# A change to a kernel

A Trainium2 kernel in raw Bass. Each change is traced through the code before it is run; then its result is given, and at the end why.

## The inputs

From the reference program:

~~~python
D_MODEL = 1024
BATCH = 1
SEQ = 512
DEPTH = 1
MLA_HEADS = 4
MLA_Q_RANK = 384
MLA_KV_RANK = 256
MLA_NOPE = 128
MLA_ROPE = 64
MLA_V = 128
ROPE_THETA = 10000.0
ATTN_BLOCK = 128
GLA_HEADS = 4
GLA_DK = 64
GLA_DV = 128
GLA_GATE_RANK = 16
GLA_GATE_NORM = 16.0
GLA_CHUNK = 64
MIX_WIDTH = MLA_HEADS * MLA_V + GLA_HEADS * GLA_DV
IN_SIZES = (MLA_Q_RANK, MLA_KV_RANK, MLA_ROPE,
            GLA_HEADS * GLA_DK, GLA_HEADS * GLA_DK, GLA_HEADS * GLA_DV,
            GLA_GATE_RANK, GLA_GATE_RANK, GLA_HEADS * GLA_DV)
IN_WIDTH = sum(IN_SIZES)
PEER_HEADS = 8
PEER_NKEYS = 128
PEER_EXPERTS = PEER_NKEYS * PEER_NKEYS
PEER_DKEY = 256
PEER_TOPK = 16
PEER_BLOCK = 128
NORM_EPS = 1e-6
kernel_name = 'hymba_mla_gla_peer_adaln_encoder'
_drawn_inputs = setup_inputs
def setup_inputs(seed: int = 0) -> dict:
    key = jax.random.key(seed)
    ks = jax.random.split(key, 32)
    L, D = DEPTH, D_MODEL
    nrm = lambda k, shape, fan: jax.random.normal(k, shape, jnp.float32) * (fan ** -0.5)
    gain = lambda k, shape: 1.0 + 0.05 * jax.random.normal(k, shape, jnp.float32)
    x = jax.random.normal(ks[0], (BATCH, SEQ, D), jnp.float32)
    c = jax.random.normal(ks[1], (BATCH, D), jnp.float32)
    offsets = jax.random.randint(ks[2], (BATCH, 1), 0, 1024, dtype=jnp.int32)
    positions = jnp.arange(SEQ, dtype=jnp.int32)[None, :] + offsets
    return {
        'x': x,
        'c': c,
        'positions': positions,
        'w_ada': 0.5 * nrm(ks[3], (L, D, 6 * D), D),
        'b_ada': 0.01 * jax.random.normal(ks[4], (L, 6 * D), jnp.float32),
        'g_pre_mix': gain(ks[5], (L, D)),
        'g_post_mix': gain(ks[6], (L, D)),
        'w_in': nrm(ks[7], (L, D, IN_WIDTH), D),
        'g_q_latent': gain(ks[8], (L, MLA_Q_RANK)),
        'w_q_up': nrm(ks[9], (L, MLA_Q_RANK, MLA_HEADS * (MLA_NOPE + MLA_ROPE)), MLA_Q_RANK),
        'g_kv_latent': gain(ks[10], (L, MLA_KV_RANK)),
        'w_kv_up': nrm(ks[11], (L, MLA_KV_RANK, MLA_HEADS * (MLA_NOPE + MLA_V)), MLA_KV_RANK),
        'w_gate_fwd': nrm(ks[12], (L, GLA_GATE_RANK, GLA_HEADS * GLA_DK), GLA_GATE_RANK),
        'b_gate_fwd': 0.1 * jax.random.normal(ks[13], (L, GLA_HEADS * GLA_DK), jnp.float32),
        'w_gate_bwd': nrm(ks[14], (L, GLA_GATE_RANK, GLA_HEADS * GLA_DK), GLA_GATE_RANK),
        'b_gate_bwd': 0.1 * jax.random.normal(ks[15], (L, GLA_HEADS * GLA_DK), jnp.float32),
        'g_gla_norm': gain(ks[16], (L, GLA_DV)),
        'w_out': nrm(ks[17], (L, MIX_WIDTH, D), MIX_WIDTH),
        'g_pre_ffn': gain(ks[18], (L, D)),
        'g_post_ffn': gain(ks[19], (L, D)),
        'w_peer_q': nrm(ks[20], (L, D, PEER_HEADS * PEER_DKEY), D),
        'sub_keys_1': nrm(ks[21], (L, PEER_NKEYS, PEER_DKEY // 2), PEER_DKEY // 2),
        'sub_keys_2': nrm(ks[22], (L, PEER_NKEYS, PEER_DKEY // 2), PEER_DKEY // 2),
        'expert_u': nrm(ks[23], (L, PEER_EXPERTS, D), D),
        'expert_v': nrm(ks[24], (L, PEER_EXPERTS, D), D),
    }
def setup_inputs(seed=0):
    import zlib
    import numpy as np
    out = dict(_drawn_inputs(seed))
    spreads = {}
    factors = {'g_q_latent': 4.312, 'g_post_ffn': 3.942}
    for name, (base, spread) in spreads.items():
        noise = np.random.default_rng([zlib.crc32(name.encode()), seed]).standard_normal(out[name].shape)
        drawn = base * np.exp(spread * noise) if base else spread * noise
        out[name] = __import__('jax').numpy.asarray(drawn.astype(out[name].dtype))
    for name, factor in factors.items():
        out[name] = (out[name] * factor).astype(out[name].dtype)
    return out
~~~

## The kernel

This version passes the check below. Parts that the changes do not touch are left out, as marked.

~~~python
import concourse.bass as bass
from concourse import mybir
from contextlib import ExitStack
P = 128
D, SEQ = 1024, 512
KD, NT = D // P, SEQ // P
Q_RANK, KV_RANK = 384, 256
MLA_H, NOPE, ROPE, DV = 4, 128, 64, 128
GLA_H, DK, CHUNK = 4, 64, 64
NCH = SEQ // CHUNK
GATE_RANK, GATE_NORM = 16, 16.0
PH, NKEYS, DKEY, TOPK = 8, 128, 256, 16
# ... lines 13 to 23 left out
N_MOD = 6 * KD
COL_B = 0
COL_GPM, COL_GQM, COL_GPF, COL_GQF = N_MOD, N_MOD + 8, N_MOD + 16, N_MOD + 24
COL_GQL = N_MOD + 32
COL_GKVL = COL_GQL + 3
COL_BG = COL_GKVL + 2
# ... lines 30 to 42 stand in the diff
O_CONST = O_COLS + NCOLS + (NCOLS & 1)
O_KEYS = O_CONST + NCONST
O_X = 1280
O_SMALL = O_X + NT * D
O_UP = 5600
O_W = O_UP + 5120
O_ADA = O_W + 8 * 1024
O_H1T = O_ADA + 8192
O_LAT = O_H1T + KD * SEQ
# ... lines 52 to 54 left out
O_R = O_KG + 2 * SEQ
O_VG = O_R + 4 * SEQ
O_GL = O_VG + 4 * SEQ
O_E = O_GL + SEQ
# ... lines 59 to 64 stand in the diff
O_FOUT = O_W
O_BC = O_H1T
O_SLOTS = [(O_ADA if b < 4 else O_LAT) + (b % 4) * 2 * D for b in range(NB)]
O_JUNK = O_LAT + 4 * 2 * D
O_H2 = O_GL
O_H2T = O_H2 + NT * D
# ... lines 71 to 77 stand in the diff
    ctx = ExitStack()
    with ctx:
        A = ctx.enter_context(nc.sbuf_tensor("arena", [P, SBUF_WORDS], f32))
        ps = ctx.enter_context(nc.psum_tensor("ps", [P, 8, 512], f32))
        def sem(name):
            return ctx.enter_context(nc.semaphore(name))
        def at(off, *shape):
            n = 1
            for s in shape:
                n *= s
            v = A[:, off:off + n]
            if len(shape) == 2:
                return v.rearrange("p (a b) -> p a b", a=shape[0])
            if len(shape) == 3:
                return v.rearrange("p (a b c) -> p a b c", a=shape[0], b=shape[1])
            return v
        cols = at(O_COLS, NCOLS)
        const = at(O_CONST, NCONST)
        ident, ones = const[:, K_ID:K_ID + P], const[:, K_ONES:K_ONES + P]
        tri = const[:, K_TRI:K_TRI + 2 * CHUNK].rearrange("p (d i) -> p d i", d=2)
        scan_keep = const[:, K_SCAN:K_SCAN + SEQ]
        iota = const[:, K_IOTA:K_IOTA + TOPK]
        keys = at(O_KEYS, 2, NKEYS)
        X = at(O_X, NT, D)
        small = at(O_SMALL, 224)
        mod = small[:, 0:N_MOD]
        ss, sd, rstd = small[:, 48:52], small[:, 52:56], small[:, 56:60]
# ... lines 105 to 107 left out
        smax = small[:, 160:176]
        eps = cols[:, COL_EPS:COL_EPS + 1]
        cact = at(O_E, D)
        craw = at(O_TAB, D)
# ... lines 112 to 124 stand in the diff
        tmp = at(O_TMP, 2, SEQ)
# ... lines 126 to 134 stand in the diff
        soft = at(O_W + 6144, 4, SEQ)
        qdec = at(O_H1T, 2, GLA_H, SEQ)
        kinv = at(O_ADA + 4096, 4, SEQ)
        kdecT = at(O_ADA + 6144, 4, SEQ)
        gtmp = at(O_END, 3, SEQ)
        kdec = at(O_ADA, 4, 2, 512)
        state = at(O_E, 4, 7 * 256)
        att = [at(O_QG, GLA_H, 512), at(O_LAT, GLA_H, 512)]
        gsq = at(O_TMP, 2, SEQ)
        grs = at(O_END, 2, SEQ)
        diag8 = at(O_E, 8, 512)
        bcast = at(O_BC, 4, D)
        wout = at(O_W, KD, D)
        h2, h2T = at(O_H2, NT, D), at(O_H2T, KD, SEQ)
        junk = at(O_JUNK, 1, D)
        yacc, ring = at(O_YACC, NT, D), [at(o, 2 * D) for o in O_SLOTS]
        wpq, qT = at(O_WQ, KD, DKEY), at(O_QT, 2, SEQ)
        fout = at(O_FOUT, NT, D)
# ... lines 153 to 168 left out
        etop = small_buf(NT * TOPK).rearrange("p (a b) -> p a b", a=NT)
        gates = small_buf(NT * TOPK).rearrange("p (a b) -> p a b", a=NT)
        adot = small_buf(NT * TOPK).rearrange("p (a b) -> p a b", a=NT)
        agelu = small_buf(NT * TOPK).rearrange("p (a b) -> p a b", a=NT)
# ... lines 173 to 188 stand in the diff
                                               sem("gate_exp"))
        vg_done, vg_evac = sem("vg_done"), sem("vg_evac")
        upq_done, up_act, up_dve = sem("upq_done"), sem("up_act"), sem("up_dve")
        s_done, max_ready, exp_done, prob_ready = (sem("s_done"), sem("max_ready"), sem("exp_done"),
# ... lines 193 to 217 left out
        def linker(eng, own):
            count = {}
            def tell(ins, s=own):
                count[s.name] = count.get(s.name, 0) + 1
                ins.then_inc(s, 1)
            def link(ins, s=own):
                tell(ins, s)
                eng.wait_ge(s, count[s.name])
            return tell, link
        def hold(eng, s, value):
# ... lines 228 to 262 stand in the diff
                load_win(n)
            sp.wait_ge(vg_done, NT)
            sp.wait_ge(kdec_ready, 8)
            sp.wait_ge(qdec_ready, 8)
            sp.dma_start(wout, wout_d).then_inc(wout_in, 16)
            sp.wait_ge(mix_ready, GLA_H)
            sp.dma_start(wpq, wpq_d[0]).then_inc(wpq_in, 16)
            with sp.Fori(1, PH) as h:
                sp.wait_ge(query_done, h * 2)
                sp.dma_start(wpq, wpq_d[bass.ds(h, 1)].rearrange("o p k n -> p (o k) n")).then_inc(wpq_in, 16)
            for t in range(NT):
                sp.wait_ge(out_ready, t + 1)
                sp.dma_start(out_d[t * P:(t + 1) * P, :], fout[:, t]).then_inc(out_written, 16)
            sp.wait_ge(out_written, 16 * NT)
        @block.gpsimd
        def _(pool):
            g = nc.gpsimd
            _, link = linker(pool, pool_step)
            for n in range(24):
                if n >= 4:
                    pool.wait_ge(ada_used, 2 * (n - 3))
                g.dma_start(ada[:, n % 4], ada_d[:, n, :, :]).then_inc(ada_in[n % 4], 16)
# ... lines 285 to 321 left out
            fetch(0)
            with pool.Fori(1, PH) as h:
                fetch(h)
        @block.scalar
# ... lines 326 to 363 stand in the diff
                act.wait_ge(z_read, i + 1)
                link(a.activation(soft[:, i], gate[:, i], ACT.Abs))
                link(a.activation(soft[:, i], soft[:, i], ACT.Exp, scale=-1.0))
                tell(a.activation(soft[:, i], soft[:, i], ACT.Ln, bias=1.0), gate_exp)
            for t in range(NT):
                act.wait_ge(vg_done, t + 1)
# ... lines 370 to 378 stand in the diff
                if i >= 1:
                    act.wait_ge(qdec_ready, 2 * i)
                    act.wait_ge(kdec_ready, 2 * i)
                tell(a.activation(gtmp[:, 0], gate[:, i], ACT.Exp, scale=1.0 / GATE_NORM), decay_dve)
                tell(a.activation(gtmp[:, 1], gate[:, i], ACT.Exp, scale=-1.0 / GATE_NORM), decay_ready)
                act.wait_ge(sums_ready, 2 * i + 2)
                tell(a.activation(gtmp[:, 2], tmp[:, i % 2], ACT.Exp, scale=1.0 / GATE_NORM), decay_ready)
                link(a.activation(edge[:, i], gate[:, i][:, (CHUNK - 1 if i < 2 else 0)::CHUNK], ACT.Exp,
                                  scale=1.0 / GATE_NORM), decay_dve)
            scale = (NOPE + ROPE) ** -0.5
            for n in range(16 + 2):
                if n < 16:
# ... lines 391 to 393 left out
                    tell(a.activation(prob[:, n % 4], ps[:, n % 4], ACT.Exp, scale=scale,
                                      bias=nmax[:, n:n + 1], accum_out=rsum[:, n:n + 1]), exp_done)
# ... lines 396 to 427 left out
            def square_y(t):
                act.wait_ge(y_done, t + 1)
                b0 = 2 * (t % 2)
                link(a.activation(junk[:, 0].rearrange("p (a b) -> p a b", a=2), ps[:, b0:b0 + 2], ACT.Square,
                                  accum_out=ss[:, t:t + 1]))
# ... lines 433 to 450 left out
            def copy_query(h, half):
# ... lines 452 to 454 left out
                a.activation(qT[:, half], ps[:, 4 + half], ACT.Copy).then_inc(query_evac, 1)
            def exp_top(h, t):
                act.wait_ge(topk_done, 4 * h + t + 1)
                a.activation(etop[:, t], tops[:, t], ACT.Exp, bias=nmx[:, t:t + 1],
                             accum_out=tsum[:, t:t + 1]).then_inc(topk_exp, 1)
            def pair(h, t, q):
# ... lines 461 to 467 left out
                for s in (2 * q, 2 * q + 1):
                    a.activation(wexp[:, t, s:s + 1], agelu[:, t, s:s + 1], ACT.Copy,
                                 scale=gates[:, t, s:s + 1]).then_inc(weight_done, 1)
                for s in (2 * q, 2 * q + 1):
# ... lines 472 to 475 left out
                    a.activation(dg[:, s % 4], ident, ACT.Copy,
                                 scale=wexp[:, t, s:s + 1]).then_inc(diag_ready, 1)
            def weigh(h, more):
                for t in range(NT):
                    for q in range(TOPK // 2):
                        first = isinstance(h, int) and h == 0 and t == 0
# ... lines 482 to 493 left out
            def last_tiles():
# ... lines 495 to 497 left out
                for half in range(2):
                    act.wait_ge(query_done, half + 1)
                    a.activation(qT[:, half, 2 * P:], ps[:, 4 + half, 2 * P:], ACT.Copy).then_inc(query_evac, 1)
            def square_sums(t):
                act.wait_ge(y_taken, NT * (PH - 1) + t + 1)
                link(a.activation(junk[:, 0], yacc[:, t], ACT.Square, accum_out=ss[:, t:t + 1]))
                link(a.activation(sd[:, t:t + 1], ss[:, t:t + 1], ACT.Sqrt, scale=1.0 / D, bias=eps),
# ... lines 505 to 517 left out
            with act.Fori(1, PH - 1) as h:
                weigh(h, True)
            weigh(PH - 1, False)
            square_sums(3)
# ... lines 522 to 559 stand in the diff
                pe.wait_ge(win_in[i % 8], 16 * (i // 8 + 1))
                w = wring[:, i % 8].rearrange("p (k m) -> p k m", k=2)
                for t in range(NT):
                    for kk in range(2):
                        k = 2 * j + kk
                        last = mm(ps[:, 4 + t], h1T[:, k, t * P:(t + 1) * P], w[:, kk], start=(k == 0),
                                  stop=(k == KD - 1), skip_group_check=True)
                    if j == 3:
                        last.then_inc(vg_done, 1)
            for u in range(16):
                if u == 0:
                    pe.wait_ge(lat_ready, 3)
# ... lines 572 to 581 stand in the diff
                    for k in range(2):
                        last = mm(ps[:, u % 4], wkvup[:, k, (u - 8) * P:(u - 7) * P], latT[:, 3 + k],
                                  start=(k == 0), stop=(k == 1))
                else:
                    for k in range(2):
                        last = mm(ps[:, u % 4], latT[:, 3 + k, (u - 12) * P:(u - 11) * P], wkvup[:, k, 512:1024],
                                  start=(k == 0), stop=(k == 1))
                last.then_inc(upq_done, 1)
            def scores(n):
# ... lines 591 to 596 left out
                mm(ps[:, n % 4], qn[:, h, q * P:(q + 1) * P], kn[:, h], start=True, stop=False)
                mm(ps[:, n % 4], qr[r:r + 64, h // 2, q * P:(q + 1) * P], krope[r:r + 64],
                   start=False, stop=True).then_inc(s_done, 1)
            def values(h):
                pe.wait_ge(pt_evac, 4 * h + 4)
                if h:
                    pe.wait_ge(o_evac, h)
# ... lines 604 to 610 stand in the diff
                scores(n)
            for n in range(16):
                pe.wait_ge(prob_ready, n + 1)
                if n >= 2:
                    pe.wait_ge(pt_evac, n - 1)
                for k in range(NT):
                    last = nc.tensor.transpose(ps[:, 4 + n % 2, k * P:(k + 1) * P],
                                               prob[:, n % 4, k * P:(k + 1) * P], ident)
                last.then_inc(pt_done, 1)
# ... lines 620 to 626 left out
            for i in range(4):
                for t in range(NT):
                    last = nc.tensor.transpose(ps[:, i, t * P:(t + 1) * P], kdecT[:, i, t * P:(t + 1) * P], ident)
                last.then_inc(kd_done, 1)
            for i in range(4):
# ... lines 632 to 641 left out
                for c in range(7):
                    cc = c if d == 0 else 7 - c
                    last = mm(ps[:, b0 + c // 2, (c % 2) * 256:(c % 2 + 1) * 256],
                              kdec[:, i, cc % 2, (cc // 2) * P:(cc // 2 + 1) * P],
                              vg[:, cc // 2, p * 256:(p + 1) * 256], start=True, stop=True)
                last.then_inc(ds_done, 1)
# ... lines 648 to 650 left out
            for d in range(2):
                for h in range(GLA_H):
                    i = d * 2 + h // 2
                    n = d * GLA_H + h
                    for t in range(NT):
                        for par in range(2):
                            k0 = t * P + par * 64
                            last = mm(ps[par * 64:par * 64 + 64, 4 + n // 2,
                                         (n % 2) * 256 + t * 64:(n % 2) * 256 + t * 64 + 64],
                                      kinv[:, i, k0:k0 + 64], qdec[:, d, h, k0:k0 + 64], start=True, stop=True)
                    last.then_inc(att_done, 1)
# ... lines 662 to 664 left out
            for h in range(GLA_H):
                p = h // 2
                for t in range(NT):
# ... lines 668 to 677 left out
                    for j, (o0, n, lhs, rhs) in enumerate(todo):
                        last = mm(ps[:, h, t * P + o0:t * P + o0 + n], lhs, rhs, start=(j == 0),
                                  stop=(j == len(todo) - 1), skip_group_check=True)
                last.then_inc(og_done, 1)
            for h in range(GLA_H):
                pe.wait_ge(gsq_ready, h + 1)
                mm(ps[:, 4 + h], ones, gsq[:, h % 2], start=True, stop=True).then_inc(gss_done, 1)
            for u in range(8):
                pe.wait_ge(diag_cols, u + 1)
                pe.wait_ge(gsd_ready, u % 4 + 1) if u < 4 else pe.wait_ge(bc_evac, u - 3)
                mm(ps[:, 4 + u % 4], ones, diag8[:, u], start=True, stop=True).then_inc(bc_done, 1)
# ... lines 689 to 691 left out
            def project_out(t):
# ... lines 693 to 699 left out
                last.then_inc(y_done, 1)
            def transpose_h2(t):
# ... lines 702 to 708 left out
                last.then_inc(h2T_done, 1)
            def first_head(t0, t1):
                pe.wait_ge(h2T_evac, 2 * t1)
                for half in range(2):
                    for k in range(KD):
                        last = mm(ps[:, 4 + half, t0 * P:t1 * P], wpq[:, k, half * P:(half + 1) * P],
                                  h2T[:, k, t0 * P:t1 * P], start=(k == 0), stop=(k == KD - 1))
                    if t0 == 2:
                        last.then_inc(query_done, 1)
                if t0 < 2:
                    last.then_inc(first_query, 1)
# ... lines 720 to 727 left out
            def tile_scores(t):
                for half in range(2):
                    c0 = (t % 2) * 256 + half * P
                    last = mm(ps[:, 6 + t // 2, c0:c0 + P], qT[:, half, t * P:(t + 1) * P], keys[:, half],
                              start=True, stop=True)
                last.then_inc(scores_done, 1)
            def query(h, half):
# ... lines 735 to 738 left out
                for k in range(KD):
                    last = mm(ps[:, 4 + half], wpq[:, k, half * P:(half + 1) * P], h2T[:, k],
                              start=(k == 0), stop=(k == KD - 1))
                last.then_inc(query_done, 1)
# ... lines 743 to 748 left out
            def expert_sums(h, t, s0=0, s1=TOPK):
                for s in range(s0, s1):
# ... lines 751 to 754 left out
                    for half in range(2):
                        last = mm(ps[:, 2 * (t % 2) + half], dg[:, s % 4],
                                  ring[(t * TOPK + s) % NB][:, D + half * 512:D + (half + 1) * 512],
                                  start=(s == 0), stop=(s == TOPK - 1))
                    last.then_inc(slot_summed, 1)
# ... lines 760 to 792 left out
                expert_head(h, True)
            expert_head(PH - 1, False)
        @block.vector
# ... lines 796 to 802 stand in the diff
            for k, (buf, quarter) in enumerate(((turn, 0.25), (ang, 0.0))):
                link(v.tensor_scalar(red, ang, 1.0 / TWO_PI, quarter, ALU.mult, ALU.add))
                link(v.tensor_scalar(red, red, ROUND, ROUND, ALU.add, ALU.subtract))
                src = ang
                for part in (PI_A, PI_B, PI_C):
                    link(v.scalar_tensor_tensor(out=buf, in0=red, scalar=-part, in1=src, op0=ALU.mult, op1=ALU.add))
# ... lines 809 to 847 stand in the diff
                link(v.reciprocal(tmp[:, j], tmp[:, j]))
                for k in range(k0, k1):
                    dve.wait_ge(proj_act, k + 1)
                    tell(v.tensor_tensor(latT[:, k], latT[:, k], tmp[:, j], ALU.mult), lat_ready)
            reduce_mods(16, 24)
            dve.wait_ge(ada_used, N_MOD)
            rest = slice(2 * KD, N_MOD)
            link(v.tensor_tensor(mod[:, rest], mod[:, rest], cols[:, rest], ALU.add))
            link(v.tensor_tensor(mod[:, GT1:GT1 + KD], mod[:, GT1:GT1 + KD], cols[:, COL_GQM:COL_GQM + KD], ALU.mult))
            link(v.scalar_tensor_tensor(out=mod[:, SC2:SC2 + KD], in0=mod[:, SC2:SC2 + KD], scalar=1.0,
                                        in1=cols[:, COL_GPF:COL_GPF + KD], op0=ALU.add, op1=ALU.mult))
            link(v.tensor_tensor(mod[:, GT2:GT2 + KD], mod[:, GT2:GT2 + KD], cols[:, COL_GQF:COL_GQF + KD], ALU.mult),
                 mods_ready)
            for i in range(4):
                dve.wait_ge(z_done, i + 1)
                tell(v.tensor_scalar(gate[:, i], ps[:, 4 + i], cols[:, COL_BG + i:COL_BG + i + 1], None, ALU.add),
                     z_read)
            for i in range(4):
                dve.wait_ge(gate_exp, i + 1)
# ... lines 867 to 873 stand in the diff
                if i >= 2:
                    dve.wait_ge(decay_ready, 2 * (i - 1))
                gc = gate[:, i].rearrange("p (c j) -> p c j", c=NCH)
                at_end = CHUNK - 1 if i < 2 else 0
                link(v.tensor_tensor(tmp[:, i % 2].rearrange("p (c j) -> p c j", c=NCH),
                                     gc[:, :, at_end:at_end + 1].to_broadcast([P, NCH, CHUNK]), gc, ALU.subtract),
                     sums_ready)
            def decayed_queries(i):
                dve.wait_ge(decay_dve, 2 * i + 2)
                for hh in range(2):
                    rows = slice(64 * hh, 64 * hh + 64)
# ... lines 885 to 891 stand in the diff
                    dve.wait_ge(s_done, n + 1)
                    link(v.reduce_max(smax[:, n:n + 1], ps[:, n % 4], AX.X))
                    link(v.tensor_scalar(nmax[:, n:n + 1], smax[:, n:n + 1], -scale, None, ALU.mult), max_ready)
                m = n - 1
                if 0 <= m < 16:
                    dve.wait_ge(exp_done, m + 1)
                    link(v.reciprocal(rinv[:, m:m + 1], rsum[:, m:m + 1]))
                    tell(v.tensor_scalar(prob[:, m % 4], prob[:, m % 4], rinv[:, m:m + 1], None, ALU.mult),
# ... lines 900 to 905 left out
            for i in range(4):
                dve.wait_ge(kd_done, i + 1)
                tell(v.tensor_copy(kdec[64:P, i, 1], ps[64:P, i]), kd_dve)
            for i in range(4):
                dve.wait_ge(ds_done, i + 1)
                b0 = 4 if i % 2 == 0 else 0
                for c in range(7):
                    add = ps[:, b0 + c // 2, (c % 2) * 256:(c % 2 + 1) * 256]
# ... lines 914 to 922 left out
            for n in range(8):
                d, h = n // GLA_H, n % GLA_H
                dve.wait_ge(att_done, (n | 1) + 1)
                for par in range(2):
                    rows = slice(64 * par, 64 * par + 64)
# ... lines 928 to 960 left out
            def topk_stage(h, t, k):
                step = [2 * k]
                def link(ins, alone=False):
                    step[0] += 1
                    ins.then_inc(topk_step, 1)
                    value = (4 * h + t) * (2 * STAGES - 1) + step[0]
                    if alone:
                        hold(dve, topk_step, value)
                    else:
                        dve.wait_ge(topk_step, value)
# ... lines 971 to 1016 left out
                else:
                    link(v.scalar_tensor_tensor(out=eidx[:, t], in0=sel[:, 0], scalar=float(NKEYS), in1=sel[:, 1],
                                                op0=ALU.mult, op1=ALU.add))
                    v.tensor_scalar(nmx[:, t:t + 1], tops[:, t, 0:1], -1.0, None, ALU.mult).then_inc(topk_done, 1)
            def finish_gates(h, t):
                dve.wait_ge(topk_exp, 4 * h + t + 1)
                v.reciprocal(tinv[:, t:t + 1], tsum[:, t:t + 1]).then_inc(tinv_done, 1)
                dve.wait_ge(tinv_done, 4 * h + t + 1)
                v.tensor_scalar(gates[:, t], etop[:, t], tinv[:, t:t + 1], None, ALU.mult).then_inc(gates_ready, 1)
            def take_sums(h, t):
# ... lines 1027 to 1033 left out
                else:
                    v.tensor_tensor(y, y, sums, ALU.add).then_inc(y_taken, 1)
            def dot(h, t, s):
                b = (t * TOPK + s) % NB
                dve.wait_ge(rows_in[b], 16 * (h * (GROUP // NB) + (t * TOPK + s) // NB + 1))
                v.tensor_tensor_reduce(out=ring[b][:, 0:D], in0=ring[b][:, 0:D], in1=h2[:, t], scale=1.0,
                                       scalar=0.0, op0=ALU.mult, op1=ALU.add,
                                       accum_out=adot[:, t, s:s + 1]).then_inc(dots_done, 1)
# ... lines 1042 to 1093 left out
def kernel(x, c, positions, w_ada, b_ada, g_pre_mix, g_post_mix, w_in, g_q_latent, w_q_up,
           g_kv_latent, w_kv_up, w_gate_fwd, b_gate_fwd, w_gate_bwd, b_gate_bwd, g_gla_norm,
           w_out, g_pre_ffn, g_post_ffn, w_peer_q, sub_keys_1, sub_keys_2, expert_u, expert_v):
    import numpy as np
# ... lines 1098 to 1100 left out
    f = np.float32
    def feature_cols(vec):
        return np.asarray(vec).reshape(-1, P).T
    def k_major(w, n):
        return np.asarray(w).reshape(-1, P, w.shape[-1]).transpose(1, 0, 2)
    p = np.arange(P)
    inv = np.float64(THETA) ** (-(p % 32) / 32.0)
    sign = np.where(p % 64 < 32, -1.0, 1.0)
    own = np.stack([inv, sign, np.full(P, EPS)], 1).astype(f)
    j, i = (p % 64)[:, None], np.arange(CHUNK)[None]
    const = np.concatenate([np.eye(P), np.ones((P, P)), j <= i, j >= i,
# ... lines 1112 to 1141 stand in the diff
    wgate = np.zeros((2 * GATE_RANK, 2, 2, P), f)
    wgate[:GATE_RANK, 0] = np.asarray(w_gate_fwd)[0].reshape(GATE_RANK, 2, P)
    wgate[GATE_RANK:, 1] = np.asarray(w_gate_bwd)[0].reshape(GATE_RANK, 2, P)
    wpq = np.asarray(w_peer_q)[0].reshape(KD, P, PH, DKEY).transpose(2, 1, 0, 3)
# ... lines 1146 to 1152 stand in the diff
    aps = [nc.dram_tensor(f"in_{k}", a.shape, mb.dt.from_np(a.dtype), kind="ExternalInput").ap()
           for k, a in ins.items()]
    out = nc.dram_tensor("out_y", (SEQ, D), mb.dt.float32, kind="ExternalOutput").ap()
    build(nc, *aps, out)
    r = run_bass_kernel_spmd(nc, [{f"in_{k}": a for k, a in ins.items()}], core_ids=[0])
    return r.results[0]["out_y"].reshape(1, SEQ, D)
~~~

## The check

Each version is built for the chip and then run in the instruction-level simulator with its race detector on. The run must end, and the outputs must be finite and agree with the reference within bounds. A version can fail by a data race, a semaphore race, a deadlock, NaN or inf, wrong values, a read of memory that it has not written, or a refusal by the build. The simulator fills memory that was never written with NaN and refuses most reads of bytes that still belong to an earlier tile. The race detector takes semaphore waits and drains, with what follows from them, as order. Queue order serves between TensorE's matmuls and transposes, except in the row-tile case below; on another engine it does not order a compute instruction's write after an earlier compute instruction's read, whatever the distance. It also counts as data races, when nothing orders them, two engines on one PSUM bank and 32-partition quadrant, reads included; two matmuls from different row tiles of one tiling mode into one bank and quadrant; and two Pool instructions in which different Q7 cores both read or both write the same 16 partitions, the cores being counted from each operand's start partition. A wait on an engine's compute instruction covers its earlier compute instructions. Most reads of SBUF or PSUM bytes last written under another tensor's name are refused, padding included.

## Change 1, to the kernel above

~~~diff
--- before.py
+++ after.py
@@ -30,13 +30,13 @@
 COL_GGLA = COL_BG + 4
 COL_INV, COL_SIGN, COL_EPS = COL_GGLA + 1, COL_GGLA + 2, COL_GGLA + 3
 NCOLS = COL_EPS + 1
-SC1, SH1, GT1, SC2, SH2, GT2 = (k * KD for k in range(6))
+GT1, SC2, SH2, GT2 = (k * KD for k in range(2, 6))
 MOD_ORDER = (1, 0, 2, 4, 3, 5)
 K_ID, K_ONES, K_TRI, K_SCAN, K_IOTA = 0, P, 2 * P, 3 * P, 3 * P + SEQ
 NCONST = K_IOTA + TOPK
-IN_TILES = 16
+IN_TILES = 14
 IN_CHUNKS = IN_TILES + 4
-CQ, CKV, KR, KRS, QG, KG, GL, RG = 0, 3, 5, 6, 7, 9, 11, 12
+CQ, CKV, KRG, QG, KG, RG = 0, 3, 5, 6, 8, 10
 NB = 8
 GROUP = NT * TOPK
 O_COLS = 0
@@ -59,6 +59,7 @@
 O_TAB = O_E + 7 * 1024
 O_TMP = O_TAB + 2 * SEQ
 O_END = O_TMP + 2 * SEQ
+O_PERM = O_END + 3 * SEQ
 SBUF_WORDS = 53200
 O_YACC = O_UP
 O_DIAG = O_YACC + NT * D
@@ -71,7 +72,7 @@
 O_TOPK = O_H2T + KD * SEQ
 O_QT = 50128
 O_WQ = SBUF_WORDS - 2048
-def build(nc, x_d, c_d, pos_d, ada_d, cols_d, const_d, keys_d, win_d, wqup_d, wkvup_d, wgate_d,
+def build(nc, x_d, c_d, pos_d, ada_d, cols_d, const_d, keys_d, win_d, perm_d, wqup_d, wkvup_d, wgate_d,
           wout_d, wpq_d, uv_d, out_d):
     f32, u32, i32 = mybir.dt.float32, mybir.dt.uint32, mybir.dt.int32
     ACT, ALU, AX = mybir.ActivationFunctionType, mybir.AluOpType, mybir.AxisListType
@@ -112,13 +113,15 @@
         xn = at(O_E + D, NT, D)
         ada = at(O_ADA, 4, 2, D)
         wring = at(O_W, 8, 1024)
-        wqup, wkvup = at(O_UP, 3, 8, P), at(O_UP + 3072, 2, 1024)
+        wqup, wkvup = at(O_UP, 3, 6, P), at(O_UP + 3072, 2, 1024)
         h1T = at(O_H1T, KD, SEQ)
         latT = at(O_LAT, 5, SEQ)
         krope = at(O_KROPE, SEQ)
         qgT, kgT = at(O_QG, 2, SEQ), at(O_KG, 2, SEQ)
         rT, vg = at(O_R, 4, SEQ), at(O_VG, NT, SEQ)
-        glT = at(O_GL, SEQ)
+        krgT = at(O_GL, SEQ)
+        perm = at(O_PERM, 3 * P)
+        swap_q, dup_k, swap_k = (perm[:, k * P:(k + 1) * P] for k in range(3))
         qn, qr, kn, vm = (at(O_E, 4, SEQ), at(O_E + 2048, 2, SEQ), at(O_E + 3072, 4, SEQ),
                           at(O_E + 5120, NT, SEQ))
         cos_t, sin_t = at(O_TAB, SEQ), at(O_TAB + SEQ, SEQ)
@@ -126,9 +129,7 @@
         latsq = at(O_E + D, 5, SEQ)
         wgate = at(O_END, 2, 2, P)
         turned = at(O_END + 512, 2, SEQ)
-        pos_i = at(O_H1T, SEQ)
-        ang = at(O_H1T + SEQ, SEQ)
-        turn = at(O_H1T + 2 * SEQ, SEQ)
+        pos_i, ang, turn = (at(O_VG + k * SEQ, SEQ) for k in range(3))
         prob, probT = at(O_ADA, 4, SEQ), at(O_ADA + 2048, NT, SEQ)
         mixT = at(O_UP, 8, SEQ)
         gate = at(O_W + 4096, 4, SEQ)
@@ -173,16 +174,17 @@
         wexp = small_buf(NT * TOPK).rearrange("p (a b) -> p a b", a=NT)
         nmx, tsum, tinv = small_buf(NT), small_buf(NT), small_buf(NT)
         dg, onehot = at(O_DIAG, 4, P), at(O_DIAG + 4 * P, 2, TOPK, TOPK)
-        small_in, x_in, up_in = sem("small_in"), [sem(f"x_in{t}") for t in range(NT)], sem("up_in")
+        c_in, small_in, x_in, up_in = sem("c_in"), sem("small_in"), [sem(f"x_in{t}") for t in range(NT)], sem("up_in")
         ada_in, ada_used = [sem(f"ada_in{k}") for k in range(4)], sem("ada_used")
         win_in = [sem(f"win_in{k}") for k in range(8)]
         wout_in, wpq_in = sem("wout_in"), sem("wpq_in")
         dve_step, act_step, pool_step = sem("dve_step"), sem("act_step"), sem("pool_step")
         c_act, ms_ready, xn_ready = sem("c_act"), sem("ms_ready"), sem("xn_ready")
         xT_done, mod1_ready, mods_ready = sem("xT_done"), sem("mod1_ready"), sem("mods_ready")
-        h1_act, h1_dve = sem("h1_act"), sem("h1_dve")
+        h1_ready, pos_in = sem("h1_ready"), sem("pos_in")
+        kr_done, kr_read = sem("kr_done"), sem("kr_read")
         angles, tables = sem("angles"), sem("tables")
-        proj_act, proj_dve = sem("proj_act"), sem("proj_dve")
+        proj_act = sem("proj_act")
         lat_done, sq_ready, ss_done, ss_read = (sem("lat_done"), sem("sq_ready"), sem("ss_done"),
                                                 sem("ss_read"))
         lat_ready, z_done, z_read, gate_exp = (sem("lat_ready"), sem("z_done"), sem("z_read"),
@@ -228,35 +230,35 @@
             eng.wait_ge(s, value)
             if not isinstance(value, int):
                 eng.nop(nofuse=True)
-        act_tiles = [i for i in range(IN_TILES) if i not in (KR, KRS)]
-        def wait_tile_evacuated(pe, i):
-            if i in (KR, KRS):
-                pe.wait_ge(proj_dve, 1 + (i == KRS))
+        def wait_unit_evacuated(pe, u):
+            if u in (6, 7):
+                pe.wait_ge(up_dve, 2 * (u - 5))
             else:
-                pe.wait_ge(proj_act, act_tiles.index(i) + 1)
-        def wait_unit_evacuated(pe, u):
-            if 4 <= u < 8:
-                pe.wait_ge(up_dve, u - 3)
-            else:
-                pe.wait_ge(up_act, u + 1 if u < 4 else u - 3)
+                pe.wait_ge(up_act, u + 1 if u < 6 else u - 1)
         block = ctx.enter_context(nc.Block())
         @block.sync
         def _(sp):
-            sp.dma_start(cols, cols_d).then_inc(small_in, 16)
-            sp.dma_start(const, const_d).then_inc(small_in, 16)
-            sp.dma_start(craw, c_d.partition_broadcast(P)).then_inc(small_in, 16)
-            sp.dma_start(pos_i.bitcast(i32), pos_d.partition_broadcast(P)).then_inc(small_in, 16)
-            for t in range(NT):
+            def load_x(t):
                 sp.dma_start(X[:, t], x_d[t * P:(t + 1) * P, :]).then_inc(x_in[t], 16)
             def load_win(n):
                 if n >= 8:
-                    sp.wait_ge(lat_done, n - 7)
+                    sp.wait_ge(lat_done, 1 if n < 11 else n - 7)
                 sp.dma_start(wring[:, n % 8], win_d[:, n, :]).then_inc(win_in[n % 8], 16)
-            sp.wait_ge(ada_used, 8)
-            for n in range(8):
+            sp.dma_start(craw, c_d.partition_broadcast(P)).then_inc(c_in, 16)
+            load_x(0)
+            load_x(1)
+            sp.dma_start(const, const_d).then_inc(small_in, 16)
+            sp.dma_start(cols, cols_d).then_inc(small_in, 16)
+            load_x(2)
+            load_x(3)
+            load_win(0)
+            for n in range(1, 8):
+                sp.wait_ge(ada_used, min(4 * n - 2, 16))
                 load_win(n)
+            sp.dma_start(pos_i.bitcast(i32), pos_d.partition_broadcast(P)).then_inc(pos_in, 16)
             sp.dma_start(keys, keys_d).then_inc(up_in, 16)
-            sp.dma_start(wgate[0:32], wgate_d).then_inc(up_in, 16)
+            sp.dma_start(perm, perm_d).then_inc(up_in, 16)
+            sp.dma_start(wgate[64:96], wgate_d).then_inc(up_in, 16)
             sp.dma_start(wqup, wqup_d).then_inc(up_in, 16)
             sp.dma_start(wkvup, wkvup_d).then_inc(up_in, 16)
             for n in range(8, IN_CHUNKS):
@@ -326,38 +328,38 @@
         def _(act):
             a = nc.scalar
             tell, link = linker(act, act_step)
-            act.wait_ge(small_in, 64)
+            act.wait_ge(c_in, 16)
             link(a.activation(cact, craw, ACT.Silu), c_act)
             for t in range(NT):
                 act.wait_ge(x_in[t], 16)
-                tell(a.activation(xn[:, t], X[:, t], ACT.Square, accum_out=ss[:, t:t + 1]))
-            act.wait_ge(act_step, NT)
-            link(a.activation(sd, ss, ACT.Sqrt, scale=1.0 / D, bias=eps), ms_ready)
-            act.wait_ge(angles, 2)
-            tell(a.activation(cos_t, turn, ACT.Sin), tables)
-            tell(a.activation(sin_t, ang, ACT.Sin, scale=cols[:, COL_SIGN:COL_SIGN + 1]), tables)
-            act.wait_ge(xT_done, 1)
-            act.wait_ge(mod1_ready, 1)
-            act.wait_ge(tables, 2)
-            for d in range(4):
-                tell(a.activation(h1T[:, d], ps[:, d], ACT.Identity, scale=mod[:, SC1 + d:SC1 + d + 1],
-                                  bias=mod[:, SH1 + d:SH1 + d + 1]), h1_act)
+                if t == 0:
+                    act.wait_ge(small_in, 32)
+                link(a.activation(xn[:, t], X[:, t], ACT.Square, accum_out=ss[:, t:t + 1]))
+                link(a.activation(sd[:, t:t + 1], ss[:, t:t + 1], ACT.Sqrt, scale=1.0 / D, bias=eps), ms_ready)
+            for d in range(KD):
+                act.wait_ge(xT_done, d + 1)
+                act.wait_ge(mod1_ready, d + 1)
+                tell(a.activation(h1T[:, d], ps[:, 4 + d % 4], ACT.Identity, scale=mod[:, 2 * d:2 * d + 1],
+                                  bias=mod[:, 2 * d + 1:2 * d + 2]), h1_ready)
             def proj_copy(i, out, **kw):
                 act.wait_ge(lat_done, i + 1)
-                tell(a.activation(out, ps[:, i % 4] if out.shape[0] == P else ps[0:32, i % 4],
-                                  kw.pop("func", ACT.Copy), **kw), proj_act)
+                tell(a.activation(out, ps[:, i % 4], kw.pop("func", ACT.Copy), **kw), proj_act)
             for i in range(5):
                 act.wait_ge(lat_done, i + 1)
                 tell(a.activation(latsq[:, i], ps[:, i % 4], ACT.Square), sq_ready)
                 proj_copy(i, latT[:, i], scale=cols[:, COL_GQL + i:COL_GQL + i + 1])
+                if i == 3:
+                    act.wait_ge(angles, 2)
+                    tell(a.activation(cos_t, turn, ACT.Sin), tables)
+                    tell(a.activation(sin_t, ang, ACT.Sin, scale=cols[:, COL_SIGN:COL_SIGN + 1]), tables)
+            proj_copy(KRG, krgT)
             for j in range(2):
                 proj_copy(QG + j, qgT[:, j], scale=DK ** -0.5)
-            for j in range(2):
-                proj_copy(KG + j, kgT[:, j])
             for j, rank in enumerate((Q_RANK, KV_RANK)):
                 act.wait_ge(ss_done, j + 1)
                 tell(a.activation(tmp[:, j], ps[:, 4 + j], ACT.Sqrt, scale=1.0 / rank, bias=eps), ss_read)
-            proj_copy(GL, glT[0:32])
+            for j in range(2):
+                proj_copy(KG + j, kgT[:, j])
             for j in range(4):
                 proj_copy(RG + j, rT[:, j], func=ACT.Silu)
             for i in range(4):
@@ -370,9 +372,10 @@
                 tell(a.activation(vg[:, t], ps[:, 4 + t], ACT.Copy), vg_evac)
             act.wait_ge(mods_ready, 1)
             act.wait_ge(ss_read, 2)
-            for u in (0, 1, 2, 3, 8, 9, 10, 11, 12, 13, 14, 15):
+            act.wait_ge(lat_ready, 5)
+            for u in (0, 1, 2, 3, 4, 5, 8, 9, 10, 11, 12, 13, 14, 15):
                 act.wait_ge(upq_done, u + 1)
-                dst = qn[:, u] if u < 4 else kn[:, u - 8] if u < 12 else vm[:, u - 12]
+                dst = qn[:, u] if u < 4 else tmp[:, u - 4] if u < 6 else kn[:, u - 8] if u < 12 else vm[:, u - 12]
                 tell(a.activation(dst, ps[:, u % 4], ACT.Copy), up_act)
             def decays(i):
                 act.wait_ge(sums_ready, 2 * i + 1)
@@ -522,38 +525,52 @@
         @block.tensor
         def _(pe):
             mm = nc.tensor.matmul
-            pe.wait_ge(small_in, 64)
+            pe.wait_ge(small_in, 32)
             for t in range(NT):
                 pe.wait_ge(xn_ready, t + 1)
-                for d in range(KD):
-                    last = nc.tensor.transpose(ps[:, d, t * P:(t + 1) * P], xn[:, t, d * P:(d + 1) * P], ident)
-            last.then_inc(xT_done, 1)
-            pe.wait_ge(h1_act, 4)
-            pe.wait_ge(h1_dve, 4)
+                for d in range(4):
+                    last = nc.tensor.transpose(ps[:, 4 + d, t * P:(t + 1) * P], xn[:, t, d * P:(d + 1) * P], ident)
+                    if t == NT - 1:
+                        last.then_inc(xT_done, 1)
+            for k in range(KD):
+                pe.wait_ge(h1_ready, k + 1)
+                if k < 4:
+                    for t in range(NT):
+                        last = nc.tensor.transpose(ps[:, 4 + k, t * P:(t + 1) * P],
+                                                   xn[:, t, (k + 4) * P:(k + 5) * P], ident)
+                    last.then_inc(xT_done, 1)
+                pe.wait_ge(win_in[k // 2], 16)
+                w = wring[:, k // 2].rearrange("p (k m) -> p k m", k=2)
+                for i in range(4):
+                    last = mm(ps[:, i], w[:, k % 2, i * P:(i + 1) * P], h1T[:, k], start=(k == 0),
+                              stop=(k == KD - 1), skip_group_check=True)
+                    if k == KD - 1:
+                        last.then_inc(lat_done, 1)
             def proj_tile(i):
                 pe.wait_ge(win_in[i % 8], 16 * (i // 8 + 1))
-                if i >= 4:
-                    wait_tile_evacuated(pe, i - 4)
+                pe.wait_ge(proj_act, i - 3)
                 w = wring[:, i % 8].rearrange("p (k m) -> p k m", k=KD)
-                rows = 32 if i == GL else P
                 for k in range(KD):
-                    last = mm(ps[0:rows, i % 4], w[:, k, 0:rows], h1T[:, k], start=(k == 0), stop=(k == KD - 1))
+                    last = mm(ps[:, i % 4], w[:, k], h1T[:, k], start=(k == 0), stop=(k == KD - 1))
                 last.then_inc(lat_done, 1)
-                return last
-            for i in range(7):
-                proj_tile(i)
+            proj_tile(4)
+            proj_tile(5)
             for j, (k0, k1) in enumerate(((0, 3), (3, 5))):
                 pe.wait_ge(sq_ready, k1)
                 for k in range(k0, k1):
                     last = mm(ps[:, 4 + j], ones, latsq[:, k], start=(k == k0), stop=(k == k1 - 1))
                 last.then_inc(ss_done, 1)
+            proj_tile(6)
+            pe.wait_ge(up_in, 80)
+            pe.wait_ge(proj_act, KRG + 1)
+            for j, m in enumerate((dup_k, swap_k)):
+                mm(ps[:, 6 + j], m[0:ROPE], krgT[0:ROPE], start=True, stop=True).then_inc(kr_done, 1)
             for i in range(7, IN_TILES):
                 proj_tile(i)
-            pe.wait_ge(up_in, 64)
-            wait_tile_evacuated(pe, GL)
             pe.wait_ge(ss_read, 2)
+            pe.wait_ge(kr_read, 2)
             for i in range(4):
-                mm(ps[:, 4 + i], wgate[0:32, i // 2, i % 2], glT[0:32], start=True, stop=True).then_inc(z_done, 1)
+                mm(ps[:, 4 + i], wgate[64:96, i // 2, i % 2], krgT[64:96], start=True, stop=True).then_inc(z_done, 1)
             pe.wait_ge(z_read, 4)
             for j in range(4):
                 i = IN_TILES + j
@@ -572,10 +589,13 @@
                 if u == 8:
                     pe.wait_ge(lat_ready, 5)
                 if u < 4:
-                    wait_tile_evacuated(pe, IN_TILES - 4 + u)
+                    pe.wait_ge(proj_act, IN_TILES - 1 - (IN_TILES - 1 - u) % 4 + 1)
                 else:
                     wait_unit_evacuated(pe, u - 4)
-                if u < 8:
+                if 6 <= u < 8:
+                    wait_unit_evacuated(pe, u - 2)
+                    last = mm(ps[:, u % 4], swap_q, tmp[:, u - 6], start=True, stop=True)
+                elif u < 6:
                     for k in range(3):
                         last = mm(ps[:, u % 4], wqup[:, k, u], latT[:, k], start=(k == 0), stop=(k == 2))
                 elif u < 12:
@@ -604,7 +624,7 @@
                 for k in range(NT):
                     last = mm(ps[:, 6], vm[:, k, h * P:(h + 1) * P], probT[:, k], start=(k == 0), stop=(k == 3))
                 last.then_inc(o_done, 1)
-            pe.wait_ge(up_act, 12)
+            pe.wait_ge(up_act, 14)
             pe.wait_ge(rope_ready, 3)
             pe.wait_ge(vg_evac, NT)
             for n in range(3):
@@ -796,7 +816,36 @@
         def _(dve):
             v = nc.vector
             tell, link = linker(dve, dve_step)
-            dve.wait_ge(small_in, 64)
+            def reduce_mods(n0, n1):
+                for n in range(n0, n1):
+                    dve.wait_ge(ada_in[n % 4], 16 * (n // 4 + 1))
+                    for j in range(2):
+                        m = 2 * n + j
+                        tell(v.tensor_tensor_reduce(out=ada[:, n % 4, j], in0=ada[:, n % 4, j], in1=cact,
+                                                    scale=1.0, scalar=0.0, op0=ALU.mult, op1=ALU.add,
+                                                    accum_out=mod[:, m:m + 1]), ada_used)
+            def normalise(t):
+                dve.wait_ge(ms_ready, t + 1)
+                link(v.reciprocal(rstd[:, t:t + 1], sd[:, t:t + 1]))
+                tell(v.tensor_scalar(xn[:, t], X[:, t], rstd[:, t:t + 1], None, ALU.mult), xn_ready)
+            def first_mods(k):
+                reduce_mods(k, k + 1)
+                dve.wait_ge(ada_used, 2 * k + 2)
+                link(v.tensor_tensor(mod[:, 2 * k:2 * k + 2], mod[:, 2 * k:2 * k + 2], cols[:, 2 * k:2 * k + 2], ALU.add))
+                link(v.scalar_tensor_tensor(out=mod[:, 2 * k:2 * k + 1], in0=mod[:, 2 * k:2 * k + 1], scalar=1.0,
+                                            in1=cols[:, COL_GPM + k:COL_GPM + k + 1], op0=ALU.add, op1=ALU.mult),
+                     mod1_ready)
+            dve.wait_ge(c_act, 1)
+            dve.wait_ge(small_in, 32)
+            normalise(0)
+            first_mods(0)
+            normalise(1)
+            normalise(2)
+            first_mods(1)
+            normalise(3)
+            for k in range(2, KD):
+                first_mods(k)
+            dve.wait_ge(pos_in, 16)
             link(v.tensor_copy(ang, pos_i.bitcast(i32)))
             link(v.tensor_scalar(ang, ang, cols[:, COL_INV:COL_INV + 1], None, ALU.mult))
             red = turned[:, 0]
@@ -809,39 +858,14 @@
                     src = buf
                 link(v.tensor_scalar(buf, buf, HALF_PI if k == 0 else 0.0, PI_MAX, ALU.add, ALU.min))
                 link(v.tensor_scalar(buf, buf, -PI_MAX, None, ALU.max), angles)
-            def reduce_mods(n0, n1):
-                for n in range(n0, n1):
-                    dve.wait_ge(ada_in[n % 4], 16 * (n // 4 + 1))
-                    for j in range(2):
-                        m = 2 * n + j
-                        tell(v.tensor_tensor_reduce(out=ada[:, n % 4, j], in0=ada[:, n % 4, j], in1=cact,
-                                                    scale=1.0, scalar=0.0, op0=ALU.mult, op1=ALU.add,
-                                                    accum_out=mod[:, m:m + 1]), ada_used)
-            dve.wait_ge(c_act, 1)
-            reduce_mods(0, 1)
-            dve.wait_ge(ms_ready, 1)
-            link(v.reciprocal(rstd, sd))
-            for t in range(NT):
-                tell(v.tensor_scalar(xn[:, t], X[:, t], rstd[:, t:t + 1], None, ALU.mult), xn_ready)
-            reduce_mods(1, 8)
-            dve.wait_ge(ada_used, 16)
-            link(v.tensor_tensor(mod[:, 0:16], mod[:, 0:16], cols[:, 0:16], ALU.add))
-            link(v.scalar_tensor_tensor(out=mod[:, SC1:SC1 + KD], in0=mod[:, SC1:SC1 + KD], scalar=1.0,
-                                        in1=cols[:, COL_GPM:COL_GPM + KD], op0=ALU.add, op1=ALU.mult),
-                 mod1_ready)
-            dve.wait_ge(xT_done, 1)
-            for d in range(4, 8):
-                tell(v.tensor_scalar(h1T[:, d], ps[:, d], mod[:, SC1 + d:SC1 + d + 1],
-                                     mod[:, SH1 + d:SH1 + d + 1], ALU.mult, ALU.add), h1_dve)
             reduce_mods(8, 12)
-            def rotate(out, straight, swapped, done, first, read):
-                dve.wait_ge(done, first)
-                link(v.tensor_tensor(turned[:, 0], ps[:, straight], cos_t, ALU.mult), read)
-                dve.wait_ge(done, first + 1)
-                link(v.tensor_tensor(turned[:, 1], ps[:, swapped], sin_t, ALU.mult), read)
+            def rotate(out, straight, swapped, read):
+                link(v.tensor_tensor(turned[:, 0], straight, cos_t, ALU.mult), read)
+                link(v.tensor_tensor(turned[:, 1], swapped, sin_t, ALU.mult), read)
                 link(v.tensor_tensor(out, turned[:, 0], turned[:, 1], ALU.add), rope_ready)
             dve.wait_ge(tables, 2)
-            rotate(krope, KR % 4, KRS % 4, lat_done, KR + 1, proj_dve)
+            dve.wait_ge(kr_done, 2)
+            rotate(krope, ps[:, 6], ps[:, 7], kr_read)
             reduce_mods(12, 16)
             for j, (k0, k1) in enumerate(((0, 3), (3, 5))):
                 dve.wait_ge(ss_read, j + 1)
@@ -867,7 +891,8 @@
                 link(v.scalar_tensor_tensor(out=gate[:, i], in0=gate[:, i], scalar=0.0, in1=soft[:, i],
                                             op0=ALU.min, op1=ALU.subtract))
             for pair in range(2):
-                rotate(qr[:, pair], 2 * pair, 2 * pair + 1, upq_done, 5 + 2 * pair, up_dve)
+                dve.wait_ge(upq_done, 7 + pair)
+                rotate(qr[:, pair], tmp[:, pair], ps[:, 2 + pair], up_dve)
             def running_sums(i):
                 g_i = gate[:, i] if i < 2 else gate[:, i][:, ::-1]
                 link(v.tensor_tensor_scan(g_i, scan_keep, g_i, 0.0, ALU.mult, ALU.add), sums_ready)
@@ -885,7 +910,7 @@
                     tell(v.tensor_tensor(qdec[rows, i // 2, 2 * (i % 2) + hh], qgT[rows, i % 2], gtmp[rows, 0],
                                          ALU.mult), qdec_ready)
             dve.wait_ge(vg_done, NT)
-            dve.wait_ge(proj_act, len(act_tiles))
+            dve.wait_ge(proj_act, IN_TILES)
             scale = (NOPE + ROPE) ** -0.5
             for n in range(16 + 2):
                 if n < 16:
@@ -1112,30 +1137,34 @@
                             np.broadcast_to(np.arange(SEQ) % CHUNK != 0, (P, SEQ)),
                             np.broadcast_to(np.arange(TOPK), (P, TOPK))], 1).astype(f)
     b6 = np.asarray(b_ada)[0].reshape(6, D)
-    cols = np.concatenate([feature_cols(b6[m]) for m in MOD_ORDER]
+    mods = [feature_cols(b6[m]) for m in MOD_ORDER]
+    cols = np.concatenate([np.stack(mods[:2], 2).reshape(P, 2 * KD)] + mods[2:]
                           + [feature_cols(g[0]) for g in (g_pre_mix, g_post_mix, g_pre_ffn, g_post_ffn)]
                           + [feature_cols(g_q_latent[0]), feature_cols(g_kv_latent[0]),
                              feature_cols(b_gate_fwd[0]), feature_cols(b_gate_bwd[0]),
                              feature_cols(g_gla_norm[0]), own], 1)
     ada = np.asarray(w_ada)[0].reshape(D, 6, KD, P)[:, list(MOD_ORDER)]
+    ada = np.concatenate([ada[:, :2].transpose(0, 2, 1, 3).reshape(D, 2 * KD, P),
+                          ada[:, 2:].reshape(D, 4 * KD, P)], 1)
     ada = ada.reshape(D, 24, 2, P).transpose(3, 1, 2, 0)
     w = np.asarray(w_in)[0]
     sizes = (Q_RANK, KV_RANK, ROPE, GLA_H * DK, GLA_H * DK, GLA_H * DV, GATE_RANK, GATE_RANK, GLA_H * DV)
     at = np.concatenate([[0], np.cumsum(sizes)])
     cq, ckv, kr, qg, kg, vg, gf, gb, r = (w[:, at[n]:at[n + 1]] for n in range(9))
-    krs = np.concatenate([kr[:, 32:], kr[:, :32]], 1)
-    pad = np.zeros((D, P - 2 * GATE_RANK), f)
-    tiles = np.concatenate([cq, ckv, kr, kr, krs, krs, qg, kg, gf, gb, pad, r], 1)
+    pad = np.zeros((D, P - ROPE - 2 * GATE_RANK), f)
+    tiles = np.concatenate([cq, ckv, kr, gf, gb, pad, qg, kg, r], 1)
+    first, vals = (m.reshape(4, 2, P, 512).transpose(2, 0, 1, 3).reshape(P, 4, 1024)
+                   for m in (tiles[:, :4 * P], vg))
     tiles = tiles.reshape(KD, P, IN_TILES, P).transpose(1, 2, 0, 3).reshape(P, IN_TILES, KD * P)
-    vals = vg.reshape(4, 2, P, 512).transpose(2, 0, 1, 3).reshape(P, 4, 1024)
+    tiles = np.concatenate([first, tiles[:, 4:]], 1)
+    a, b = np.arange(P)[:, None], np.arange(P)[None]
+    other = b - b % 64 + (b + 32) % 64
+    perm = np.concatenate([a == other, a == b % 64, a == (b + 32) % 64], 1).astype(f)
     win = np.concatenate([tiles, vals], 1)
     wq = np.asarray(w_q_up)[0].reshape(Q_RANK, MLA_H, NOPE + ROPE)
     nope, rp = wq[:, :, :NOPE], wq[:, :, NOPE:]
-    rps = np.concatenate([rp[:, :, 32:], rp[:, :, :32]], 2)
-    units = [nope[:, h] for h in range(4)]
-    for pair in range(2):
-        units += [m[:, 2 * pair:2 * pair + 2].reshape(Q_RANK, P) for m in (rp, rps)]
-    wqup = np.stack(units, 1).reshape(3, P, 8, P).transpose(1, 0, 2, 3)
+    units = [nope[:, h] for h in range(4)] + [rp[:, 2 * k:2 * k + 2].reshape(Q_RANK, P) for k in range(2)]
+    wqup = np.stack(units, 1).reshape(3, P, 6, P).transpose(1, 0, 2, 3)
     wkv = np.asarray(w_kv_up)[0].reshape(KV_RANK, MLA_H, NOPE + DV)
     wkv = np.concatenate([wkv[:, :, :NOPE].reshape(KV_RANK, 512), wkv[:, :, NOPE:].reshape(KV_RANK, 512)], 1)
     wkvup = k_major(wkv, 1024)
@@ -1146,7 +1175,7 @@
     keys = np.stack([np.asarray(sub_keys_1)[0].T, np.asarray(sub_keys_2)[0].T], 1)
     uv = np.concatenate([np.asarray(expert_u)[0], np.asarray(expert_v)[0]], 1)
     ins = dict(x=np.asarray(x)[0], c=np.asarray(c)[0], pos=np.asarray(positions)[0], ada=ada, cols=cols,
-               const=const, keys=keys, win=win, wqup=wqup, wkvup=wkvup, wgate=wgate,
+               const=const, keys=keys, win=win, perm=perm, wqup=wqup, wkvup=wkvup, wgate=wgate,
                wout=k_major(np.asarray(w_out)[0], D), wpq=wpq, uv=uv)
     ins = {k: np.ascontiguousarray(a) for k, a in ins.items()}
     nc = bacc.Bacc("TRN2", target_bir_lowering=False, num_devices=1)
~~~

### Trace

1. The diff, in order.
- Constants: `IN_TILES` 16 to 14; tile map CQ 0, CKV 3, KRG 5, QG 6, KG 8, RG 10; SC1 and SH1 go.
- `O_PERM = O_END + 3 * SEQ`, 384 words; new input `perm_d`.
- Views: `wqup` 6 units, `krgT` at O_GL, `pos_i`, `ang`, `turn` moved from O_H1T to O_VG.
- Semaphores: `c_in`, `h1_ready`, `pos_in`, `kr_done`, `kr_read` added; `h1_act`, `h1_dve`, `proj_dve` dropped.
- Sync queue: new load order, `load_win` threshold, `wgate[64:96]`.
- ACT: per-tile statistics, all eight h1T copies, KRG copy, units 4 and 5 into `tmp`.
- PE: transposes through banks 4 to 7, first four tiles k-major in banks 0 to 3, rope by permutation matmuls, z from rows 64 to 96.
- DVE: `first_mods`, `normalise`, later angles, new `rotate`.
- Host: interleaved mods, repacked `win`, `perm`, `wqup`.

2. Layout in words. O_W = 10720, O_ADA = 18912, O_H1T = 27104. The O_LAT to O_KG lines are partly left out, but O_WQ = 53200 - 2048 = 51152 and `wpq` arrives only after `mix_ready`. `perm` starts exactly where `gtmp` (3*SEQ at O_END) ends. `wgate` takes O_END..+512 and `turned` the next 1024, so `perm` is untouched by both.

3. Host columns: 384 + 256 + 64 + 32 + 32 pad = 768 = 6 tiles, then qg 6-7, kg 8-9, r 10-13. That matches the constants. `first` gives chunk j holding k = 2j and 2j+1 with 512 columns each, which is what `wring[:, k // 2]` with `w[:, k % 2, i * P:...]` reads. The mods interleave as columns 2d (scale) and 2d+1 (shift), matching `mod[:, 2 * d:2 * d + 1]`. Consistent.

4. Start-up: can it deadlock? Sync issues win n = 1 after `ada_used` 2, n = 4 after 14, n = 5 and later after 16. `first_mods(0..7)` gives 16 with no dependence on win. `pos` follows load 7, then DVE waits `pos_in` 16 and makes the angles. ACT waits `angles` 2 only at i == 3, after h1T copies that need just `mod1_ready` 8. Win 8 waits `lat_done` 1, given by PE at k = 7. No cycle.

5. PSUM in the new head. The first transposes fill banks 4..7; ACT reads bank 4 + d % 4 after `xT_done` d+1. PE rewrites bank 4+k only after `h1_ready` k+1, and k = 4..7 transpose nothing. The four tiles hold banks 0..3, one group per bank, started at k == 0. The Trainium skill's PSUM page says a first matmul clears bits in its own bank and quadrants only, so the groups do not disturb each other. Closed.

6. Ring reuse for n = 8..13. Slots 0..2 are read for k = 0..5; `lat_done` 1 comes from a k = 7 matmul after all of those. n = 11 waits 4, when slot 3's last reader is done. n = 12 waits 5 (tile 4). n = 17 waits 10 (tile 9, slot 1). The DMA side closes.

7. Rope. `kr_done` 2 precedes `rotate(krope, ps[:, 6], ps[:, 7], kr_read)`; z waits `kr_read` 2 and `ss_read` 2 before writing banks 4..7. dup_k and swap_k use K = 64 at row 0, and z uses K = 32 at row 64 on both operands; the ordering is by semaphore. `up_in` 80 counts five DMAs: keys, perm, wgate, wqup, wkvup.

8. `tmp` for units 4 and 5: ACT waits `lat_ready` 5, which follows DVE's last read of `tmp`. PE unit 6 waits `wait_unit_evacuated(pe, 4)`, `up_act` 5; unit 7 waits 6. DVE waits `upq_done` 7 + pair. Unit 10 waits `up_dve` 2, unit 11 waits 4, unit 12 waits `up_act` 7, which is unit 8's copy in ACT's order. Counts agree. `running_sums` writes `tmp` after `upq_done` 8 and linked rotates.

9. Angles at O_VG: `vg` is written by ACT after the Sin reads. In between ACT waits `z_read`, which DVE gives after `tables` 2. That closes it.

10. What does 14 tiles do to the value chunks? PE: `i = IN_TILES + j`, then `w = wring[:, i % 8]`. With 16 tiles, i = 16..19 used slots 0..3, words O_W..O_W+4096. With 14, i = 14, 15, 16, 17 use slots 6, 7, 0, 1. Slot 6 is O_W + 6144..7168 and slot 7 is O_W + 7168..8192.
Who else writes there? `soft = at(O_W + 6144, 4, SEQ)` is 2048 words, exactly slots 6 and 7. `gate = at(O_W + 4096, 4, SEQ)` is exactly slots 4 and 5, whose last tiles 12 and 13 are complete before z, so gate is clean.

11. Is `soft` ordered after the value matmuls? ACT's loop is `act.wait_ge(z_read, i + 1)`, then `link(a.activation(soft[:, i], gate[:, i], ACT.Abs))`. For i = 0 it starts on the first `z_read`. PE does `pe.wait_ge(z_read, 4)` and only then the j loop, which reads slot 6 at j = 0 and slot 7 at j = 1; `vg_done` comes only at j == 3. ACT's `vg_done` wait stands after the whole soft loop. Between the RG copies and the soft loop the printed lines have no other wait.
Thus soft[:, 0] and soft[:, 1] cover slot 6, soft[:, 2] and soft[:, 3] cover slot 7, and nothing orders these writes against the PE reads. With i = 0 ACT may write even before PE begins j = 0.

12. Could a DMA wait save it? Chunk 14 is issued after `lat_done` 7, and ACT never waits `win_in[6]`, so the DMA write of slot 6 is not ordered against soft[:, 0] either. PE waits `win_in[6]` for 32, but that is on PE alone. The conflict remains in both directions.

13. Weighing. Start-up, bank use, ring loads, rope counts and `tmp` all close. The failing place is the shift of the value weights into slots 6 and 7, which `soft` overwrites while PE has still to read them. It holds on every schedule, as no semaphore path exists; the spoiled weights would also give wrong values, but the race detector meets the unordered accesses first. The forecast is a data race in SBUF between ACT's `soft` writes and the win chunks 14 and 15.

Verdict before the run: it fails with a data race (chance of passing: 3 in 100).

### Result

The version failed with a data race.

~~~text
RaceCondition: Single-core race (core 0)
WRITE(arena) without proper synchronization with prior op WRITE(arena) that updates win_in6 to 32, but this WRITE only waited on win_in6 >= 16. The prior op is SDMA packets on HWDGE queue of SP (qSPDynamicHW) engines 0,1,2,3,4,5,6,7,8,9,10,11,12,13,14,15 (#27 on engine 0).
Prior Instruction I-93 :  SP DMACopy wait:S[lat_done]>=7 out=[dt.float32@arena_set+16864:[[53200, 128], [1, 1024]]] in=[dt.float32@in_win_set+14336:[[18432, 128], [1, 1024]]] queue=qSPDynamicHW mode=Copy oob_is_err=True cce_op=AluOpType.bypass single_packet=False ant_dge_precooked=True  update:S[win_in6]+=16
Current Instruction I-1093 : ACT Activation wait:S[z_read]>=1 out=[dt.float32@arena_set+16864:[[53200, 128], [1, 512]]] in=[dt.float32@arena_set+14816:[[53200, 128], [1, 512]], 0, 1, 0] func=ActivationFunctionType.Abs  update:S[act_step]++1
~~~

## Trying a fix

Steps 10 to 12 found this: 16864 is O_W + 6144, slot 6, where `soft[:, 0]` meets chunk 14 (14336 = 14 * 1024). The DMA takes `win_in6` to 32; ACT knows only 16. ACT needs a `vg_done` wait before the first `soft` write.

~~~diff
--- before.py
+++ after.py
@@ -363,4 +363,5 @@
             for j in range(4):
                 proj_copy(RG + j, rT[:, j], func=ACT.Silu)
+            act.wait_ge(vg_done, 1)
             for i in range(4):
                 act.wait_ge(z_read, i + 1)
~~~

The first `vg_done` comes at j == 3, after PE has waited for chunks 14 and 15 and read slots 6 and 7, so both DMA writes and reads precede every `soft` write. The new risk is a cycle, but the value matmuls need only `z_read` 4 and the loads, neither of which waits for `gate_exp`. A fault hidden behind this one, likely in left-out lines if anywhere, is the remaining doubt. Chance of passing: 88 in 100.

The patched version passed the check.

The pass confirms that `act.wait_ge(vg_done, 1)` orders `soft` after chunks 14 and 15 and their readers; the patched version was not run on a chip. It cures the fault. The soft loop can no longer overlap the value matmuls up to the first token tile of the last chunk; only the tiles `t = 1` to `3` at `j == 3` can still run beside it. "ACT needs" is too strong, as the wait is one remedy: sending the value chunks back to slots 0 to 3, with the load waits set to the last readers of those slots, is another. "need only `z_read` 4 and the loads" omits PE's earlier `ss_read`, `kr_read` and `proj_act` waits. They close no cycle: ACT gives `ss_read` and `proj_act` before the new wait, and DVE gives `kr_read` without `gate_exp`.

## Why change 1 failed

The rule that decides is that a write over bytes that an earlier DMA fills must be ordered after that DMA's completion, here shown by its full completion count, as in the message and the Trainium skill's DMA page. Before the change slots 6 and 7 last held tiles 14 and 15, finished before z.

A chip could be harmed too: engines synchronize only by semaphores, so the value weights can be overwritten before PE reads them (not run).

The trace in hindsight. Steps 10 to 12 decided it: the slot shift, the overlap with `soft`, and the unordered DMA write of slot 6. In step 4 a clause is false: it says the h1T copies "need just `mod1_ready` 8", but ACT also waits `xT_done` d + 1, and from `xT_done` 6 on PE gives it behind its `win_in[0]` and, for 8, `win_in[1]` waits. The finding of no cycle stands, since win 1 needs only `ada_used` 2. Step 12's "ACT never waits `win_in[6]`" fits the message, whose 16 is inherited through other waits. Step 13 overstates: what holds on every schedule is the missing order, not the overwriting. If PE reads slots 6 and 7 before ACT writes there, the values are right, so wrong values are possible and not certain; they were not seen in the run.

The patched version keeps the start-up order, bank use, rope counts and `tmp` hand-over, so the closings of steps 4 to 9 hold in the simulator. Step 2 noted left-out offset lines, on which the finding does not rest.

To carry over. When a change alters the number of chunks in a ring addressed by `i % 8`, recompute which slots the last chunks occupy and compare them with every buffer laid over the ring, checking what orders each overlay write after both the DMA and the reader.
